# Finer-grained start of the first input projection: split first weight load, early hand-off of the first transposed block, and a longer TensorE warm-up

A Trainium2 kernel in raw Bass, reviewed for correctness before it was run.

## The reference

~~~python
import jax, jax.numpy as jnp
from jax import lax
import numpy as np
D_MODEL = 1024
BATCH = 1
SEQ = 256
DEPTH = 1
D_MIX = D_MODEL
HEAD_DIM = 64
MLSTM_HEADS = (D_MIX // 2) // HEAD_DIM
MOBA_HEADS = (D_MIX // 2) // HEAD_DIM
MLSTM_WIDTH = MLSTM_HEADS * HEAD_DIM
MOBA_WIDTH = MOBA_HEADS * HEAD_DIM
MLSTM_CHUNK = 128
CONV_WIDTH = 4
MOBA_BLOCK = 256
MOBA_TOPK = 3
MOBA_Q_CHUNK = 64
N_EXPERTS = 32
TOP_K = 4
D_FF = D_MODEL
SWIGLU_LIMIT = 7.0
SWIGLU_ALPHA = 1.702
PLE_DIM = 256
RMS_EPS = 1e-6
PROJ_COLS = 4 * MLSTM_WIDTH + 2 * MLSTM_HEADS + 3 * MOBA_WIDTH
kernel_name = "hymba_mlstm_moba_moe_block"
def rmsnorm(x, g):
    xf = x.astype(jnp.float32)
    y = xf * lax.rsqrt(jnp.mean(xf * xf, axis=-1, keepdims=True) + RMS_EPS)
    return (y * g.astype(jnp.float32)).astype(x.dtype)
def alibi_slopes(n_heads):
    return jnp.exp2(-8.0 * jnp.arange(1, n_heads + 1, dtype=jnp.float32) / n_heads)
def causal_conv_silu(u, w, b):
    K = w.shape[0]
    S = u.shape[1]
    up = jnp.pad(u, ((0, 0), (K - 1, 0), (0, 0)))
    y = b + up[:, 0:S] * w[0]
    for j in range(1, K):
        y = y + up[:, j:j + S] * w[j]
    return jax.nn.silu(y)
def mlstm_chunkwise(q, k, v, i_pre, f_pre):
    B, H, S, Dh = q.shape
    L = MLSTM_CHUNK
    NC = S // L
    lf = jax.nn.log_sigmoid(f_pre.astype(jnp.float32))
    def to_chunks(a):
        a = a.astype(jnp.float32)
        return jnp.moveaxis(a.reshape(a.shape[:2] + (NC, L) + a.shape[3:]), 2, 0)
    xs = (to_chunks(q), to_chunks(k), to_chunks(v), to_chunks(i_pre), to_chunks(lf))
    causal = jnp.tril(jnp.ones((L, L), dtype=bool))
    def step(carry, inp):
        C, n, m = carry
        q_, k_, v_, i_, f_ = inp
        b = jnp.cumsum(f_, axis=-1)
        logD = b[..., :, None] - b[..., None, :] + i_[..., None, :]
        logD = jnp.where(causal, logD, -jnp.inf)
        inter = b + m[..., None]
        m_t = jnp.maximum(inter, jnp.max(logD, axis=-1))
        Dm = jnp.exp(logD - m_t[..., None])
        sc_inter = jnp.exp(inter - m_t)
        s = jnp.einsum('bhtd,bhsd->bhts', q_, k_) * Dm
        num = jnp.einsum('bhts,bhsd->bhtd', s, v_) + sc_inter[..., None] * jnp.einsum('bhvk,bhtk->bhtv', C, q_)
        den = jnp.sum(s, axis=-1) + sc_inter * jnp.einsum('bhk,bhtk->bht', n, q_)
        h = num / jnp.maximum(jnp.abs(den), jnp.exp(-m_t))[..., None]
        bL = b[..., -1]
        logw = bL[..., None] - b + i_
        m_new = jnp.maximum(bL + m, jnp.max(logw, axis=-1))
        w = jnp.exp(logw - m_new[..., None])
        decay = jnp.exp(bL + m - m_new)
        C_new = decay[..., None, None] * C + jnp.einsum('bhs,bhsv,bhsk->bhvk', w, v_, k_)
        n_new = decay[..., None] * n + jnp.einsum('bhs,bhsk->bhk', w, k_)
        return (C_new, n_new, m_new), h
    init = (jnp.zeros((B, H, Dh, Dh), jnp.float32), jnp.zeros((B, H, Dh), jnp.float32),
            jnp.zeros((B, H), jnp.float32))
    _, hs = lax.scan(step, init, xs)
    return jnp.moveaxis(hs, 0, 2).reshape(B, H, S, Dh)
def moba_attention(q, k, v):
    B, H, S, Dh = q.shape
    BS = MOBA_BLOCK
    Qc = MOBA_Q_CHUNK
    S_pad = -(-S // BS) * BS
    q = q.astype(jnp.float32)
    pad = ((0, 0), (0, 0), (0, S_pad - S), (0, 0))
    k = jnp.pad(k.astype(jnp.float32), pad)
    v = jnp.pad(v.astype(jnp.float32), pad)
    NB = S_pad // BS
    n_sel = min(MOBA_TOPK, NB)
    kb = k.reshape(B, H, NB, BS, Dh)
    vb = v.reshape(B, H, NB, BS, Dh)
    kmean = jnp.mean(kb, axis=3)
    slopes = alibi_slopes(H)
    blk_ids = jnp.arange(NB)
    in_blk = jnp.arange(BS)
    gather = jax.vmap(jax.vmap(lambda blocks, idx: blocks[idx]))
    def one_chunk(c):
        t0 = c * Qc
        qc = lax.dynamic_slice_in_dim(q, t0, Qc, axis=2)
        pos_q = t0 + jnp.arange(Qc)
        own = t0 // BS
        gate = jnp.einsum('bhqd,bhnd->bhqn', qc, kmean)
        gate = jnp.where(blk_ids < own, gate, -jnp.inf)
        _, sel = lax.top_k(gate, n_sel)
        sel_valid = sel < own
        ks = gather(kb, sel)
        vs = gather(vb, sel)
        s_sel = jnp.einsum('bhqd,bhqjkd->bhqjk', qc, ks)
        pos_sel = sel[..., None] * BS + in_blk
        dist_sel = (pos_q[:, None, None] - pos_sel).astype(jnp.float32)
        s_sel = s_sel - slopes[:, None, None, None] * dist_sel
        s_sel = jnp.where(sel_valid[..., None], s_sel, -jnp.inf)
        k_own = lax.dynamic_index_in_dim(kb, own, axis=2, keepdims=False)
        v_own = lax.dynamic_index_in_dim(vb, own, axis=2, keepdims=False)
        s_own = jnp.einsum('bhqd,bhkd->bhqk', qc, k_own)
        dist_own = pos_q[:, None] - (own * BS + in_blk)[None, :]
        s_own = s_own - slopes[:, None, None] * dist_own.astype(jnp.float32)
        s_own = jnp.where(dist_own >= 0, s_own, -jnp.inf)
        scores = jnp.concatenate([s_sel.reshape(B, H, Qc, n_sel * BS), s_own], axis=-1)
        probs = jax.nn.softmax(scores, axis=-1)
        p_sel = probs[..., :n_sel * BS].reshape(B, H, Qc, n_sel, BS)
        p_own = probs[..., n_sel * BS:]
        return (jnp.einsum('bhqjk,bhqjkd->bhqd', p_sel, vs)
                + jnp.einsum('bhqk,bhkd->bhqd', p_own, v_own))
    outs = lax.map(one_chunk, jnp.arange(S // Qc))
    return jnp.moveaxis(outs, 0, 2).reshape(B, H, S, Dh)
def moe_ffn(h, w_router, b_router, w_gu, b_gu, w_dn, b_dn):
    B, S, D = h.shape
    t = h.reshape(B * S, D)
    logits = (t @ w_router + b_router).astype(jnp.float32)
    top_vals, top_idx = lax.top_k(logits, TOP_K)
    wts = jax.nn.softmax(top_vals, axis=-1)
    gates = jnp.sum(jax.nn.one_hot(top_idx, N_EXPERTS, dtype=jnp.float32) * wts[..., None], axis=1)
    y = jnp.zeros((B * S, D), jnp.float32)
    for e in range(N_EXPERTS):
        hu = t @ w_gu[e] + b_gu[e]
        glu = jnp.minimum(hu[:, :D_FF], SWIGLU_LIMIT)
        lin = jnp.clip(hu[:, D_FF:], -SWIGLU_LIMIT, SWIGLU_LIMIT)
        act = glu * jax.nn.sigmoid(SWIGLU_ALPHA * glu) * (lin + 1.0)
        y = y + gates[:, e:e + 1] * (act @ w_dn[e] + b_dn[e])
    return y.reshape(B, S, D)
def setup_inputs(seed: int = 0) -> dict:
    key = jax.random.key(seed)
    ks = jax.random.split(key, 24)
    L = DEPTH
    def nrm(k, shape, scale):
        return jax.random.normal(k, shape, jnp.float32) * scale
    return {
        "x": nrm(ks[0], (BATCH, SEQ, D_MODEL), 1.0),
        "p": nrm(ks[1], (DEPTH, BATCH, SEQ, PLE_DIM), 1.0),
        "mix_norm_g": 1.0 + nrm(ks[2], (L, D_MODEL), 0.02),
        "w_in": nrm(ks[3], (L, D_MODEL, PROJ_COLS), D_MODEL ** -0.5),
        "conv_w": nrm(ks[4], (L, CONV_WIDTH, 2 * MLSTM_WIDTH), CONV_WIDTH ** -0.5),
        "conv_b": nrm(ks[5], (L, 2 * MLSTM_WIDTH), 0.02),
        "igate_b": nrm(ks[6], (L, MLSTM_HEADS), 0.1),
        "fgate_b": jnp.linspace(3.0, 6.0, MLSTM_HEADS, dtype=jnp.float32) + nrm(ks[7], (L, MLSTM_HEADS), 0.1),
        "mlstm_head_g": 1.0 + nrm(ks[8], (L, MLSTM_HEADS, HEAD_DIM), 0.02),
        "q_norm_g": 1.0 + nrm(ks[9], (L, HEAD_DIM), 0.02),
        "k_norm_g": 1.0 + nrm(ks[10], (L, HEAD_DIM), 0.02),
        "w_out": nrm(ks[11], (L, D_MIX, D_MODEL), D_MIX ** -0.5),
        "ffn_norm_g": 1.0 + nrm(ks[12], (L, D_MODEL), 0.02),
        "w_router": nrm(ks[13], (L, D_MODEL, N_EXPERTS), D_MODEL ** -0.5),
        "b_router": nrm(ks[14], (L, N_EXPERTS), 0.01),
        "w_gate_up": nrm(ks[15], (L, N_EXPERTS, D_MODEL, 2 * D_FF), D_MODEL ** -0.5),
        "b_gate_up": nrm(ks[16], (L, N_EXPERTS, 2 * D_FF), 0.02),
        "w_down": nrm(ks[17], (L, N_EXPERTS, D_FF, D_MODEL), D_FF ** -0.5),
        "b_down": nrm(ks[18], (L, N_EXPERTS, D_MODEL), 0.02),
        "ple_norm_g": 1.0 + nrm(ks[19], (L, D_MODEL), 0.02),
        "w_ple_gate": nrm(ks[20], (L, D_MODEL, D_MODEL), D_MODEL ** -0.5),
        "w_ple_proj": nrm(ks[21], (L, PLE_DIM, D_MODEL), PLE_DIM ** -0.5),
    }
def reference(x, p, mix_norm_g, w_in, conv_w, conv_b, igate_b, fgate_b, mlstm_head_g,
              q_norm_g, k_norm_g, w_out, ffn_norm_g, w_router, b_router, w_gate_up,
              b_gate_up, w_down, b_down, ple_norm_g, w_ple_gate, w_ple_proj):
    B, S, _ = x.shape
    Wm, Hm, Wb, Hb = MLSTM_WIDTH, MLSTM_HEADS, MOBA_WIDTH, MOBA_HEADS
    splits = [2 * Wm, 3 * Wm, 4 * Wm, 4 * Wm + Hm, 4 * Wm + 2 * Hm,
              4 * Wm + 2 * Hm + Wb, 4 * Wm + 2 * Hm + 2 * Wb]
    def heads(a, n):
        return a.reshape(B, S, n, HEAD_DIM).transpose(0, 2, 1, 3)
    scale = HEAD_DIM ** -0.5
    for l in range(DEPTH):
        h = rmsnorm(x, mix_norm_g[l])
        u = h @ w_in[l]
        ml_qk, ml_v, ml_o, ml_i, ml_f, mb_q, mb_k, mb_v = jnp.split(u, splits, axis=-1)
        ml_qk = causal_conv_silu(ml_qk, conv_w[l], conv_b[l])
        q_m = heads(ml_qk[..., :Wm], Hm) * scale
        k_m = heads(ml_qk[..., Wm:], Hm)
        v_m = heads(ml_v, Hm)
        i_pre = (ml_i + igate_b[l]).transpose(0, 2, 1)
        f_pre = (ml_f + fgate_b[l]).transpose(0, 2, 1)
        h_m = mlstm_chunkwise(q_m, k_m, v_m, i_pre, f_pre)
        h_m = rmsnorm(h_m, mlstm_head_g[l][:, None, :])
        h_m = h_m.transpose(0, 2, 1, 3).reshape(B, S, Wm) * jax.nn.sigmoid(ml_o.astype(jnp.float32))
        q_b = rmsnorm(heads(mb_q, Hb), q_norm_g[l]) * scale
        k_b = rmsnorm(heads(mb_k, Hb), k_norm_g[l])
        v_b = heads(mb_v, Hb)
        h_b = moba_attention(q_b, k_b, v_b).transpose(0, 2, 1, 3).reshape(B, S, Wb)
        mix = jnp.concatenate([h_m, h_b], axis=-1).astype(x.dtype) @ w_out[l]
        x = x + mix.astype(x.dtype)
        y = moe_ffn(rmsnorm(x, ffn_norm_g[l]), w_router[l], b_router[l], w_gate_up[l],
                    b_gate_up[l], w_down[l], b_down[l])
        x = x + y.astype(x.dtype)
        g = jax.nn.sigmoid((rmsnorm(x, ple_norm_g[l]) @ w_ple_gate[l]).astype(jnp.float32))
        x = x + (g * (p[l] @ w_ple_proj[l]).astype(jnp.float32)).astype(x.dtype)
    return x
_drawn_inputs = setup_inputs
def setup_inputs(seed=0):
    import zlib
    import numpy as np
    out = dict(_drawn_inputs(seed))
    spreads = {}
    factors = {'igate_b': 64.0,
     'q_norm_g': 4.822,
     'b_gate_up': 5.928,
     'b_down': 6.833,
     'ple_norm_g': 46.166}
    for name, (base, spread) in spreads.items():
        noise = np.random.default_rng([zlib.crc32(name.encode()), seed]).standard_normal(out[name].shape)
        drawn = base * np.exp(spread * noise) if base else spread * noise
        out[name] = __import__('jax').numpy.asarray(drawn.astype(out[name].dtype))
    for name, factor in factors.items():
        out[name] = (out[name] * factor).astype(out[name].dtype)
    return out
~~~

## The kernel before

This version passed the check below.

Parts that the change does not touch are left out, as marked.

~~~python
from contextlib import ExitStack
import concourse.bass as bass
from concourse import mybir
F32 = mybir.dt.float32
I32 = mybir.dt.int32
U32 = mybir.dt.uint32
ALU = mybir.AluOpType
ACT = mybir.ActivationFunctionType
AX = mybir.AxisListType
P = 128
EPS = 1e-6
LIMIT = 7.0
ALPHA = 1.702
TOP_K = 4
MASKED = -1.0e30
RING = 11
X_SLOT = 10
SLOTS = 64
def hybrid_layer(nc, x, p, mix_norm_g, w_in, conv_w, conv_b, igate_b, fgate_b, mlstm_head_g, q_norm_g,
                 k_norm_g, w_out, ffn_norm_g, w_router, b_router, w_gate_up, b_gate_up, w_down, b_down,
                 ple_norm_g, w_ple_gate, w_ple_proj, out):
    S, D = x.shape[1:]
    H, DH = mlstm_head_g.shape[1:]
    E = w_router.shape[2]
    PLE = p.shape[3]
    K = D // P
    TT = S // P
    W = H * DH
    CONV = conv_w.shape[1]
    PAIRS = E // 2
    NB = 512
    HALVES = D // NB
    IG = 4 * W
    MB = IG + 2 * H
    SECTIONS = [MB, MB + W, MB + 2 * W, 0, W, 2 * W, 3 * W]
    CHUNK_QK, CHUNK_WO_B, CHUNK_WO_A = 3, 7, 8
    J_NORM, J_VB, J_QK, J_V, J_O = 0, 4, 6, 14, 16
    JOB_CHUNK = [0, 0, 1, 1, 2, 2, 3, 3, 3, 3, 4, 4, 4, 4, 5, 5, 6, 6]
    JOBS = len(JOB_CHUNK)
    MOE0 = 9
    PRE_SLOT = [0, 1, 2, 3, 4, 5, 0, 1, 2]
    MOE_SLOT = [3, 4, 5, 6, 0, 9, 1, 7, 2, 8, X_SLOT]
    LATE = 16 * 7
    GATE_STEPS = 10
    POST = 7
    CONSTS = 13
    PER_PAIR = 12
    PER_PASS = PER_PAIR * PAIRS
    PLE_PAIR = 12
    BIAS_PAIR = 5
    NEXT_PAIR = 13
    PLE_AT = PER_PAIR * PLE_PAIR + 5
    POSITIONS = PER_PASS + 1
    FINALS = 2
    TRI = P + S
    ROWS = 10
    QUADS = TT * HALVES
    ROUNDS = PAIRS
    assert S == 2 * P and D == 2 * NB and W == NB and 2 * DH == P and PLE == 2 * P and E == 32
    assert RING == len(MOE_SLOT) and X_SLOT == RING - 1
    UP0, UP1, DOWN0, DOWN1 = [(0, 0, c) for c in range(4)], [(0, 1, c) for c in range(4)], [(1, 0, 0), (1, 0, 1)], [(1, 1, 0), (1, 1, 1)]
    STREAM = UP0 + UP1[0:1] + DOWN0 + UP1[1:4] + DOWN1
    LAST_STREAM = UP0 + UP1 + DOWN0 + DOWN1
    CHUNKS = [(pair,) + part for pair in range(PAIRS) for part in (LAST_STREAM if pair == PAIRS - 1 else STREAM)]
    assert len(CHUNKS) == PER_PASS
    AT = CHUNKS[:PLE_AT] + [None] + CHUNKS[PLE_AT:]
    HALVED = [RING, POSITIONS - 1]
    SLOT_OF = []
    for n in range(POSITIONS + FINALS):
        if n < RING:
            SLOT_OF.append(MOE_SLOT[n])
        else:
            idle = {s: max(i for i in range(n) if SLOT_OF[i] == s) for s in MOE_SLOT
                    if s != X_SLOT and (n <= PLE_AT or s != SLOT_OF[PLE_AT])}
            SLOT_OF.append(min(idle, key=idle.get))
    X3_SLOT = SLOT_OF[POSITIONS - 6]
    SPLIT = [MOE_SLOT.index(8), MOE_SLOT.index(X_SLOT), MOE_SLOT.index(2)]
    assert X3_SLOT not in (SLOT_OF[PLE_AT], *SLOT_OF[POSITIONS:])
    ctx = ExitStack()
    with ctx:
        def sb(name, shape, dt=F32):
            return ctx.enter_context(nc.sbuf_tensor(name, shape, dt))
        def sem(name):
            return ctx.enter_context(nc.semaphore(name))
        hu = ctx.enter_context(nc.psum_tensor("hu", [P, 4, NB], F32))
        po = ctx.enter_context(nc.psum_tensor("po", [P, 2, NB], F32))
        aux = ctx.enter_context(nc.psum_tensor("aux", [P, 2, NB], F32))
# ... lines 88 to 122 left out
        CONST_SLOT = 9
# ... lines 124 to 131 left out
        VX = TT * H * (DH + 1)
# ... lines 133 to 159 left out
        xg = num_xg[:, VX:VX + K * P].rearrange("p (k s) -> p k s", k=K)
        onehot = num_xg[:, NB:NB + S].rearrange("p (t e s) -> p t e s", t=TT, e=2)
        gatesT = num_xg[64:64 + E, NB + S:NB + 2 * S]
        ghot = early[:, 0:2 * S].rearrange("p (t e r s) -> p t e r s", t=TT, e=2, r=2)
        ghotT = early[:, 2 * S:4 * S].rearrange("p (e t) -> p e t", e=2)
        junk = early[:, 2816:2816 + NB]
        x2T = num_xg[:, 0:K * S].rearrange("p (t k s) -> p t k s", t=TT, k=K)
        lpart = early[:, 2048:2048 + S]
        eq = early[:, 2304:2304 + S].rearrange("p (t e k) -> p t e k", t=TT, e=E)
        xg0 = early[:, 2048:2048 + K * P].rearrange("p (k s) -> p k s", k=K)
        out_s = [num_xg[:, 0:NB], early[:, 4 * S:4 * S + NB]]
        pT = ple_s[:, TT - 1, D - NB:D].rearrange("p (k s) -> p k s", s=S)
        lin2 = ring[:, X3_SLOT, 0:TT * D].rearrange("p (t d) -> p t d", t=TT)
        y_junk = early[:, 2560:2560 + NB]
        x3T = ring[:, X3_SLOT, TT * D:TT * D + K * S].rearrange("p (k s) -> p k s", k=K)
        zeros = early[:, 0:P]
        sq_junk = early[:, 2 * S:2 * S + D]
        const_ready = sem("const_ready")
        zero_ready = sem("zero_ready")
        zeros_ready = sem("zeros_ready")
        forget_sel = sem("forget_sel")
        count_consts = sem("count_consts")
        x_loaded = [sem(f"x_loaded{t}") for t in range(TT)]
        wr_loaded = sem("wr_loaded")
        rows_loaded = sem("rows_loaded")
        mix_loaded = sem("mix_loaded")
        first_loaded = sem("first_loaded")
        second_loaded = sem("second_loaded")
        third_loaded = sem("third_loaded")
        rowb_ps = sem("rowb_ps")
        small_loaded = sem("small_loaded")
        late_loaded = sem("late_loaded")
        wo_ps = sem("wo_ps")
        wo_half = sem("wo_half")
        half_added = sem("half_added")
        ring_full = [sem(f"ring_full{i}") for i in range(RING)]
        chunk_done = sem("chunk_done")
        job_ps = sem("job_ps")
        gpart_ps = sem("gpart_ps")
        gpart_ready = sem("gpart_ready")
        ss_ready = sem("ss_ready")
        sum_ready = sem("sum_ready")
        part_summed = sem("part_summed")
        root_warm = sem("root_warm")
        root_ready = sem("root_ready")
        rstd_ready = sem("rstd_ready")
        post_act = sem("post_act")
        post_sq = sem("post_sq")
        xq_ps = sem("xq_ps")
        xq_ready = sem("xq_ready")
        wr_ready = sem("wr_ready")
        lpart_ps = sem("lpart_ps")
        lpart_ready = sem("lpart_ready")
        logit_ps = sem("logit_ps")
        route = sem("route")
        mask_ready = sem("mask_ready")
        negtop_ready = sem("negtop_ready")
        gates_ready = sem("gates_ready")
        pos_ps = sem("pos_ps")
        cols_ps = sem("cols_ps")
        cols_ready = sem("cols_ready")
        xs_ready = sem("xs_ready")
        xT_ps = sem("xT_ps")
        hT_act = sem("hT_act")
        hT_dve = sem("hT_dve")
        gate_ps = sem("gate_ps")
        gate_step = sem("gate_step")
        gate_act = sem("gate_act")
        gcol_ps = sem("gcol_ps")
        acol_ready = sem("acol_ready")
        emc_ready = sem("emc_ready")
        conv_step = sem("conv_step")
        qk_ready = sem("qk_ready")
        v_ready = sem("v_ready")
        sq_ready = sem("sq_ready")
        nstat = sem("nstat")
        nroot = sem("nroot")
        normed_ready = sem("normed_ready")
        normT_ps = sem("normT_ps")
        bqT_ready = sem("bqT_ready")
        vb_ready = sem("vb_ready")
        og_ready = sem("og_ready")
        ogg_ready = sem("ogg_ready")
        negm_stored = sem("negm_stored")
        negbc_loaded = sem("negbc_loaded")
        mscore_ps = sem("mscore_ps")
        expo_ready = sem("expo_ready")
        dmat_ready = sem("dmat_ready")
        dmask_ready = sem("dmask_ready")
        smat_ready = sem("smat_ready")
# ... lines 250 to 304 left out
        stored = sem("stored")
        w_in_k = w_in[0].rearrange("(p k) n -> p k n", k=K)
        w_out_k = w_out[0].rearrange("(k p) n -> p k n", p=P)
        w_pg_k = w_ple_gate[0].rearrange("(k p) n -> p k n", p=P)
# ... lines 309 to 313 left out
        out_dst = out[0].rearrange("(t p) d -> p t d", p=P)
        def slot(n, width, parts):
            return ring[:, PRE_SLOT[n], 0:parts * width].rearrange("p (k n) -> p k n", n=width)
        def wait_chunk(eng, n):
# ... lines 318 to 344 left out
        def last_of_chunk(j):
            return j + 1 == JOBS or JOB_CHUNK[j + 1] != JOB_CHUNK[j]
        def done_job(j, ins):
            ins.then_inc(chunk_done if last_of_chunk(j) else job_ps, 1)
# ... lines 349 to 354 left out
            return pair + 1 + (pair >= NEXT_PAIR)
        def gathers(pair):
            return 2 + 2 * selections(pair - 1) if pair else 2
        QUAD_BANKS = [hu[:, 2, :], hu[:, 3, :], po[:, 0, :], po[:, 1, :]]
        def moe_slot(m):
            return arena[:, 0:4096] if SLOT_OF[m] == X_SLOT else ring[:, SLOT_OF[m], :]
        def gated(expert):
            return num_xg[:, VX:VX + NB] if expert == E - 1 else early[:, 3072:3072 + NB]
        X3_BANKS = [po[:, 1, :], hu[:, 0, :], hu[:, 2, :], hu[:, 3, :]]
        LAST_BANKS = [aux[:, 0, :], aux[:, 1, :], hu[:, 1, :], po[:, 0, :]]
        FIN = [(0, 0, NB), (1, 0, NB), (2, 0, NB), (3, 0, NB // 2), (3, NB // 2, NB)]
        def fin_bank(q, lo, hi):
            return (po[:, 1, :] if lo else LAST_BANKS[q])[:, lo:hi]
        def out_bank(q, lo):
            return po[:, 0, :] if lo else hu[:, q, :]
        def quad(buf, q):
            return buf[:, q // HALVES, (q % HALVES) * NB:(q % HALVES + 1) * NB]
        xt_d = nc.dram_tensor("xt_scratch", (P, TT, D), F32).ap()
        negm_d = nc.dram_tensor("negm_scratch", (H, S), F32).ap()
        block = ctx.enter_context(nc.Block())
        @block.sync
        def _(sp):
            sp.dma_start(xt[:, 0, :], x_src[:, 0, :]).then_inc(x_loaded[0], 16)
            def load(n, dst, src):
                if n >= 6:
                    sp.wait_ge(chunk_done, n - 6 + 1)
                sp.dma_start(dst, src).then_inc(ring_full[PRE_SLOT[n]], 16)
            for k, loaded in ((0, first_loaded), (2, second_loaded), (4, third_loaded)):
                sp.dma_start(slot(0, NB, K)[:, k:k + 2, :], w_in_k[:, k:k + 2, SECTIONS[0]:SECTIONS[0] + NB]).then_inc(loaded, 16)
            sp.dma_start(xt[:, 1, :], x_src[:, 1, :]).then_inc(x_loaded[1], 16)
            load(0, slot(0, NB, K)[:, 6:K, :], w_in_k[:, 6:K, SECTIONS[0]:SECTIONS[0] + NB])
            sp.wait_ge(zero_ready, 2)
            sp.dma_start(w_if[:, :, 0:2 * H], w_in_k[:, :, IG:IG + 2 * H]).then_inc(small_loaded, 16)
            for n in range(1, len(SECTIONS)):
                load(n, slot(n, NB, K), w_in_k[:, :, SECTIONS[n]:SECTIONS[n] + NB])
                if n == 5:
                    sp.dma_start(pt_in[:], p_src).then_inc(late_loaded, 16)
                    sp.dma_start(g_head[:], mlstm_head_g[0].rearrange("h d -> (h d)")
                                 .rearrange("(o n) -> o n", o=1).to_broadcast([P, W])).then_inc(late_loaded, 16)
                    sp.dma_start(g_perm[:], ffn_norm_g[0].rearrange("(q k) -> q k", k=K)).then_inc(late_loaded, 16)
                    sp.dma_start(brb[:], b_router.to_broadcast([P, E])).then_inc(late_loaded, 16)
            load(CHUNK_WO_B, slot(CHUNK_WO_B, D, 4), w_out_k[:, 4:8, :])
            sp.wait_ge(gate_step, GATE_STEPS)
            sp.dma_start(w_r[:], w_router[0].rearrange("(k p) e -> p k e", p=P)).then_inc(wr_loaded, 16)
            for j in range(2):
                sp.dma_start(bias[32 * j:32 * j + E, :], b_gate_up[0][:, j * D:(j + 1) * D]).then_inc(late_loaded, 16)
            sp.dma_start(bias[64:64 + E, :], b_down[0]).then_inc(late_loaded, 16)
            sp.wait_ge(negm_stored, 16)
            sp.dma_start(negbc.rearrange("p h s -> p (h s)"), negm_d.rearrange("h s -> (h s)").rearrange("(o n) -> o n", o=1)
                         .to_broadcast([P, H * S])).then_inc(negbc_loaded, 16)
            load(CHUNK_WO_A, slot(CHUNK_WO_A, D, 4), w_out_k[:, 0:4, :])
            def load_position(m):
                dst = moe_slot(m)
                full = ring_full[SLOT_OF[m]]
                if AT[m] is None:
                    sp.dma_start(w_pp, w_pp_k).then_inc(full, 16)
# ... lines 411 to 414 left out
                if m == RING:
                    sp.dma_start(dst[:, D:2 * D], src[:, D:2 * D]).then_inc(half_loaded, 16)
                elif m == POSITIONS - 2:
                    sp.dma_start(dst[:, 0:2 * D], src[:, 0:2 * D]).then_inc(down_half, 16)
                    sp.dma_start(dst[:, 2 * D:4 * D], src[:, 2 * D:4 * D]).then_inc(full, 16)
                elif m in HALVED:
                    sp.dma_start(dst[:, 0:2 * D], src[:, 0:2 * D]).then_inc(half_loaded, 16)
                else:
# ... lines 423 to 437 left out
            def refill(ps, m):
                if m == RING:
                    sp.wait_ge(half_done, ps * 3 + 1)
                    load_columns(m, 0, D, refill_quarter)
                    sp.wait_ge(half_done, ps * 3 + 2)
                elif m == RING + 1:
                    sp.wait_ge(half_done, ps * 3 + 3)
                    load_columns(m, 0, 2 * D, next_half)
# ... lines 446 to 455 left out
            FREED = {3: 4, 4: 5, 5: 6, 6: 7, 0: 7, 1: 8}
            for m in range(RING):
                if MOE_SLOT[m] in FREED:
                    sp.wait_ge(chunk_done, FREED[MOE_SLOT[m]])
                    load_position(m)
                elif MOE_SLOT[m] == CONST_SLOT:
                    sp.wait_ge(dmask_ready, H)
                    sp.wait_ge(ogg_ready, TT)
                    load_position(m)
                    sp.wait_ge(mscore_ps, H // 2)
                    load_columns(SPLIT[0], 2 * D, 4 * D, part_loaded[0])
                elif MOE_SLOT[m] == 7:
                    sp.wait_ge(hm_ready, 2)
                    load_position(m)
                    load_columns(SPLIT[1], 2 * D, 4 * D, part_loaded[1])
                elif MOE_SLOT[m] == 2:
                    sp.wait_ge(wo_half, 1)
                    load_columns(m, 0, 2 * D, part_loaded[2])
                    sp.wait_ge(chunk_done, MOE0)
                    load_columns(m, 2 * D, 4 * D, ring_full[2])
                elif MOE_SLOT[m] == 8:
                    load_columns(m, 0, 2 * D, ring_full[8])
                else:
# ... lines 479 to 579 left out
        def _(pe):
            mm = nc.tensor.matmul
            tr = nc.tensor.transpose
            def evacuated(j):
                if j < J_VB:
                    pe.wait_ge(normed_ready, j - J_NORM + 1)
                elif j < J_QK:
                    pe.wait_ge(vb_ready, j - J_VB + 1)
                elif j < J_V:
                    pe.wait_ge(conv_step, CONV * (j - J_QK + 1))
                elif j < J_O:
                    pe.wait_ge(v_ready, j - J_V + 1)
                else:
                    pe.wait_ge(og_ready, j - J_O + 1)
            def job(j):
# ... lines 595 to 598 left out
                if JOB_CHUNK[j - 1] != n:
                    wait_chunk(pe, n)
                if j < J_QK or j >= J_V:
                    tt = j % 2
                    for k in range(K):
                        last = mm(bank, hT[:, k, tt * P:(tt + 1) * P], slot(n, NB, K)[:, k, :],
                                  start=(k == 0), stop=(k == K - 1))
                else:
                    ct = (j - J_QK) % 4
                    for k in range(K):
                        last = mm(bank[:, 0:S], slot(n, NB, K)[:, k, ct * P:(ct + 1) * P], hT[:, k, :],
                                  start=(k == 0), stop=(k == K - 1))
                done_job(j, last)
            def w_out_part(q, ks, lo=0, hi=NB):
                tt, b = divmod(q, HALVES)
                bank = out_bank(q, lo)
                for k in ks:
                    n = CHUNK_WO_B if k >= 4 else CHUNK_WO_A
                    last = mm(bank[:, lo:hi], mixT[:, k, tt * P:(tt + 1) * P],
                              slot(n, D, 4)[:, k % 4, b * NB + lo:b * NB + hi], start=(k == 4), stop=(k == 3))
                return last
            def keep_warm(bank, count):
                for j in range(count):
                    tr(bank[:, j % 4 * P:(j % 4 + 1) * P], ident[:], ident[:])
            pe.wait_ge(zeros_ready, 1)
            for j in range(7):
                mm(hu[:, 1, j % 4 * P:(j % 4 + 1) * P], zeros, zeros, start=True, stop=True)
            pe.wait_ge(const_ready, 2)
            def raw_transposes(tt):
                pe.wait_ge(x_loaded[tt], 16)
                for k in range(K):
                    last = tr(QUAD_BANKS[2 * tt + k // 4][:, (k % 4) * P:(k % 4 + 1) * P], xt[:, tt, k:D:K], ident[:])
                    if k % 4 == 3:
                        last.then_inc(xT_ps, 1)
            def raw_job(tt, ks):
                for k in ks:
                    last = mm(hu[:, tt, :], rawT[:, k, tt * P:(tt + 1) * P], slot(0, NB, K)[:, k, :], start=(k == 0),
                              stop=(k == K - 1), skip_group_check=True)
                return last
            raw_transposes(0)
            for k in range(4):
                pe.wait_ge(hT_act, k + 1)
                if k == 0:
                    pe.wait_ge(first_loaded, 16)
                elif k == 2:
                    pe.wait_ge(second_loaded, 16)
                raw_job(0, [k])
            pe.wait_ge(hT_dve, 1)
            pe.wait_ge(third_loaded, 16)
            raw_job(0, range(4, 6))
            raw_transposes(1)
            wait_chunk(pe, 0)
            done_job(0, raw_job(0, range(6, K)))
            for tt in range(TT):
                pe.wait_ge(rstd_ready, tt + 1)
                last = mm(hu[:, 3, tt * P:(tt + 1) * P], stat[:, 16 + tt:17 + tt].to_broadcast([P, P]), ident[:], start=True, stop=True)
            last.then_inc(rowb_ps, 1)
            pe.wait_ge(hT_act, 8)
            pe.wait_ge(hT_dve, 2)
            pe.wait_ge(small_loaded, 16 * 3)
            for k in range(K):
                c = 32 * (k % 4)
                last = mm(aux[c:c + 32, 1, 0:S], w_if[:, k, :], rawT[:, k, :], start=(k < 4), stop=(k >= 4),
                          skip_group_check=True)
            last.then_inc(gpart_ps, 1)
            pe.wait_ge(rows_loaded, 16 * 8)
            for k in range(K):
                last = tr(hu[:, 2, k * ROWS:(k + 1) * ROWS], rows[:, k * P:(k + 1) * P], ident[0:ROWS, 0:ROWS])
            last.then_inc(cols_ps, 1)
            raw_job(1, range(0, 2))
            pe.wait_ge(gpart_ready, 2)
            pe.wait_ge(const_ready, 6)
            pe.wait_ge(forget_sel, 4)
            mm(aux[0:E + H, 0, 0:S], sel_part[:], gpart, start=True, stop=True).then_inc(gate_ps, 1)
            done_job(1, raw_job(1, range(2, K)))
            def norm_transposes(i):
                pe.wait_ge(normed_ready, i + 1)
                if i >= 2:
                    pe.wait_ge(bqT_ready, i - 1)
                elif i == 0:
                    pe.wait_ge(gate_step, GATE_STEPS)
                for j in range(4):
# ... lines 681 to 698 left out
            def moba_scores(i):
# ... lines 700 to 703 left out
                for tt, (lo, hi) in enumerate(((0, P), (P, TRI))):
                    for h in (2 * i, 2 * i + 1):
                        r = head_rows(h)
                        q, k = bqT[r, h // 2, :], bqT[r, 4 + h // 2, :]
                        last = mm(po[:, h % 2, lo:hi], q[:, tt * P:(tt + 1) * P], k[:, 0:hi - lo], start=True, stop=True)
                last.then_inc(bscore_ps, 1)
            def moba_transposes(h):
# ... lines 711 to 720 left out
            def moba_values(i):
# ... lines 722 to 727 left out
                for tt, (lo, hi) in enumerate(((0, S), (S, TRI))):
                    for h in (2 * i, 2 * i + 1):
                        last = mm(bank[head_rows(h), tt * P:S], vb[:, tt, h * DH:(h + 1) * DH], dmat[:, h % 2, lo:hi],
                                  start=(tt == 0), stop=(tt == 1), skip_group_check=True)
                last.then_inc(bo_ps, 1)
# ... lines 733 to 742 left out
            def mlstm_scores(i):
# ... lines 744 to 749 left out
                for lo in (0, P):
                    for h in (2 * i, 2 * i + 1):
                        r = head_rows(h)
                        q, k = qkT[r, h // 2, :], qkT[r, 4 + h // 2, :]
                        last = mm(po[:, h % 2, 2 * lo:2 * lo + S - lo], k[:, lo:lo + P], q[:, lo:S], start=True, stop=True)
                last.then_inc(mscore_ps, 1)
            def mlstm_num(h):
# ... lines 757 to 764 left out
                bank = aux[:, h % 2, :]
                mm(bank[:, 0:n], s[:, 0:P], vx[:, 0, h, :], start=True, stop=True)
                mm(bank[:, n:2 * n], s[:, P:S], vx[:, 0, h, :], start=True, stop=False)
                mm(bank[:, n:2 * n], s[:, S:TRI], vx[:, 1, h, :], start=False, stop=True).then_inc(num_ps, 1)
            def output_transposes(grp, bank):
                pe.wait_ge(hm_ready, grp + 1)
# ... lines 771 to 815 left out
            def logit_parts(tt, ks=range(K)):
                for k in ks:
                    c = 32 * (k % 4)
                    last = mm(aux[c:c + E, tt, 0:P], w_r[:, k, :], x2T[:, tt, k, :], start=(k < 4),
                              stop=(k >= 4), skip_group_check=True)
                return last
            def logits(tt):
                pe.wait_ge(lpart_ready, tt + 1)
                mm(aux[:, tt, P:P + E], lpart[:, tt * P:(tt + 1) * P], sel_part[:, 0:E], start=True, stop=True).then_inc(logit_ps, 1)
            def gather_part(tt, ks):
                for k in ks:
                    last = mm(hu[:, 2 + k // 4, (k % 4) * P:(k % 4 + 1) * P], h2[:, tt, k * P:(k + 1) * P],
                              onehot[:, tt, :, :].rearrange("p e s -> p (e s)"), start=(tt == 0 and k % 4 == 0), stop=(tt == 1),
                              skip_group_check=True)
                return last
            def counts_here():
                pe.wait_ge(mask_ready, 1)
                pe.wait_ge(count_consts, 3)
                pe.wait_ge(hmT_ready, 2)
                mm(po[:, 0, 0:E], before[:], mask[:, 0, :], start=True, stop=True).then_inc(pos_ps, 1)
            pe.wait_ge(y_done, 1)
            quad_transposes(0, hu[:, 0, :])
# ... lines 838 to 861 left out
            logit_parts(1, range(6, K)).then_inc(lpart_ps, 1)
            mm(po[:, 1, 0:E], ones[:], mask[:, 0, :], start=True, stop=False, skip_group_check=True)
            pe.wait_ge(onehot_ready, 1)
            logits(1)
            pe.wait_ge(xs_ready, TT + 1)
            gather_part(0, range(0, 6))
            pe.wait_ge(mask_ready, 2)
            mm(po[:, 1, 0:E], before[:], mask[:, 1, :], start=False, stop=True, skip_group_check=True).then_inc(pos_ps, 1)
            gather_part(0, range(6, K))
            pe.wait_ge(onehot_ready, 2)
# ... lines 872 to 874 left out
            def gather_half(c, bank):
                for k in range(4 * c, 4 * c + 4):
                    for tt in range(TT):
                        last = mm(bank[:, (k % 4) * P:(k % 4 + 1) * P], h2[:, tt, k * P:(k + 1) * P],
                                  onehot[:, tt, :, :].rearrange("p e s -> p (e s)"), start=(tt == 0), stop=(tt == TT - 1))
                last.then_inc(xg_ps, 1)
            def scatter_expert(q, e, bank, more=False):
                tt, n = divmod(q, HALVES)
                r = slice(n * SLOTS, (n + 1) * SLOTS)
                return mm(bank, ghotT[r, e, tt * P:(tt + 1) * P], out_s[e][r, :], start=(e == 0), stop=(e == 1 and not more))
            def scatter(tt, biases):
                for e in range(2):
                    for n in range(HALVES):
                        last = scatter_expert(HALVES * tt + n, e, aux[:, n, :], biases)
                if biases:
                    for n in range(HALVES):
                        last = mm(aux[:, n, :], gatesT[:, tt * P:(tt + 1) * P], bias[64:64 + E, n * NB:(n + 1) * NB],
                                  start=False, stop=True)
                last.then_inc(scatter_ps, 1)
# ... lines 894 to 899 left out
            def ple(q):
                tt, n = divmod(q, HALVES)
                for k in range(PLE // P):
                    last = mm(aux[:, n, :], pT[:, k, tt * P:(tt + 1) * P], w_pp[:, k, n * NB:(n + 1) * NB],
                              start=(k == 0), stop=(k == PLE // P - 1))
                last.then_inc(ple_ps, 1)
            def expert_rows(part, expert):
                return sel_part[32 * part:32 * part + E, expert:expert + 1].to_broadcast([E, SLOTS])
            def up_bias(e, expert, first):
                for b in range(2):
                    for n in range(HALVES):
                        mm(hu[n * SLOTS:(n + 1) * SLOTS, 2 * e + b, :], expert_rows(b, expert),
                           bias[32 * b:32 * b + E, n * NB:(n + 1) * NB], start=first, stop=False, skip_group_check=True)
            def up_block(e, rows_of, w, k, first, halves=range(2)):
                for b in halves:
                    for n in range(HALVES):
                        o = k % 2 * 2 * D + b * D + n * NB
                        last = mm(hu[n * SLOTS:(n + 1) * SLOTS, 2 * e + b, :], rows_of[:, k, e * SLOTS:(e + 1) * SLOTS],
                                  w[:, o:o + NB], start=first, stop=(k == K - 1), skip_group_check=True)
                return last
# ... lines 920 to 923 left out
            def gate_rows():
                for tt in range(TT):
                    last = mm(aux[64:64 + E, 0, tt * P:(tt + 1) * P], gates[:, tt, :], ident[:], start=True, stop=True)
                last.then_inc(gatesT_ps, 1)
            def ghot_transposes():
# ... lines 929 to 933 left out
            def down_rows(expert, h, w, bank, fs):
                for f in fs:
                    for n in range(HALVES):
                        o = f * D + n * NB
                        actT = gated(expert).rearrange("p (f s) -> p f s", s=P)
                        last = mm(bank[n * SLOTS:(n + 1) * SLOTS, :], actT[:, f, h * SLOTS:(h + 1) * SLOTS], w[:, o:o + NB],
                                  start=(h == 0 and f == 0), stop=(h == 1 and f == 3), skip_group_check=True)
                return last
            pe.wait_ge(npass_ready, 1)
            npass = pe.value_load(npass_i[0:1, 0:1], min_val=1, max_val=S // SLOTS)
            with pe.Fori(0, npass) as ps:
                for pair in range(PAIRS):
                    pairs = ps * PAIRS
                    experts = ps * (2 * PAIRS)
                    def up_chunk(e, c):
# ... lines 949 to 955 left out
                        rows_of = xg if pair else xg0
                        first = c == 0 and (e == 1 or pair == 0)
                        if m == 0:
                            for b in range(2):
# ... lines 960 to 964 left out
                        up_block(e, rows_of, w, 2 * c + 1, False).then_inc(chunk_done, 1)
                        if c == 2 and e == 0 and pair == 0:
                            up_bias(0, 0, False)
                    def down_chunk(e, h, bank):
# ... lines 969 to 1116 left out
        def _(dve):
            v = nc.vector
            v.memset(zeros, 0.0).then_inc(zeros_ready, 1)
            def rstd(i):
                dve.wait_ge(root_ready, i + 1)
# ... lines 1122 to 1126 left out
            for tt in range(TT):
                dve.wait_ge(xT_ps, 2 * tt + 2)
                v.tensor_tensor(rawT[:, 4:K, tt * P:(tt + 1) * P], QUAD_BANKS[2 * tt + 1].rearrange("p (k t) -> p k t", k=4),
                                g_mix[:, 4:K].rearrange("p (k o) -> p k o", o=1).to_broadcast([P, 4, P]), ALU.mult)\
# ... lines 1131 to 1315 left out
            def exponents(h):
                d = decays[:, h % 4, :]
                if h == 0:
                    dve.wait_ge(negbc_loaded, 16)
                elif h == 2:
                    dve.wait_ge(bo_ps, H // 2)
                v.tensor_scalar(d[:, 0:S], negbc[:, h, :], acol[:, 0, h:h + 1], 0.0, ALU.add, ALU.min).then_inc(expo_ready, 1)
# ... lines 1323 to 1333 left out
            for i in range(H // 2):
                for h in (2 * i, 2 * i + 1):
                    if i == 3 and h == 6:
                        mlstm_output(0)
                    weighted_scores(h)
# ... lines 1339 to 1390 left out
            with dve.Fori(0, npass) as ps:
                for pair in range(PAIRS):
# ... lines 1393 to 1427 left out
                    if pair == 1:
                        dve.wait_ge(keep_ready, ps * 2 + 1)
                        for tt in range(TT):
# ... lines 1431 to 1436 left out
                            for n in range(HALVES):
# ... lines 1438 to 1441 left out
                                v.scalar_tensor_tensor(out=xq, in0=x2, scalar=stat[:, 8 + TT + tt:9 + TT + tt], in1=xq,
                                                       op0=ALU.mult, op1=ALU.add).then_inc(y_done, 1)
                    elif pair:
                        for tt in range(TT):
                            dve.wait_ge(scatter_ps, ps * (TT * ROUNDS) + ((pair - 1) * TT + tt + 1))
# ... lines 1447 to 1486 left out
                if i == 0:
                    dve.wait_ge(ple_ready, npass * QUADS)
                v.tensor_tensor(quad(xs, q)[:, lo:hi], quad(lin2, q)[:, lo:hi], quad(ple_s, q)[:, lo:hi], ALU.mult)\
                 .then_inc(fin_step, 1)
                dve.wait_ge(fin_step, 2 * i + 1)
                v.tensor_tensor(quad(xs, q)[:, lo:hi], quad(xs, q)[:, lo:hi], quad(xt, q)[:, lo:hi], ALU.add).then_inc(fin_step, 1)
        @block.scalar
        def _(act):
            a = nc.scalar
            def root(i, src, wait):
                if wait:
                    act.wait_ge(sum_ready, i - 1)
                a.activation(stat[:, 8 + i:9 + i], src, ACT.Sqrt, scale=1.0 / D, bias=eps_t[:]).then_inc(root_ready, 1)
            act.dma_start(g_mix[:], mix_norm_g[0].rearrange("(p k) -> p k", k=K)).then_inc(mix_loaded, 16)
            act.dma_start(ig_bias[:], igate_b.rearrange("o h -> h o")).then_inc(small_loaded, 16)
            act.dma_start(fg_bias[E:E + H, :], fgate_b.rearrange("o h -> h o")).then_inc(small_loaded, 16)
            act.wait_ge(const_ready, 1)
            a.activation(emc[:, 0, 0:1], eps_t[:], ACT.Sqrt).then_inc(root_warm, 1)
            act.wait_ge(zero_ready, 1)
            act.dma_start(rows[1:2, :], ple_norm_g).then_inc(rows_loaded, 16)
            act.dma_start(rows[2:2 + CONV, :], conv_w[0]).then_inc(rows_loaded, 16)
            act.dma_start(rows[6:7, :], conv_b).then_inc(rows_loaded, 16)
            for r, g in ((7, q_norm_g), (8, k_norm_g)):
                for c in range(2):
                    act.dma_start(rows[r:r + 1, c * DH:(c + 1) * DH], g).then_inc(rows_loaded, 16)
            act.dma_start(rows[9:10, :], ffn_norm_g).then_inc(rows_loaded, 16)
            def raw_half(tt):
                act.wait_ge(xT_ps, 2 * tt + 1)
                for k in range(4):
                    a.activation(rawT[:, k, tt * P:(tt + 1) * P], QUAD_BANKS[2 * tt][:, k * P:(k + 1) * P], ACT.Copy,
                                 scale=g_mix[:, k:k + 1]).then_inc(hT_act, 1)
            def row_root(tt):
                act.wait_ge(x_loaded[tt], 16)
                if tt:
                    act.wait_ge(ss_ready, tt)
                a.activation(sq_junk[:], xt[:, tt, :], ACT.Square, accum_out=stat[:, tt:tt + 1]).then_inc(ss_ready, 1)
                act.wait_ge(ss_ready, tt + 1)
                root(tt, stat[:, tt:tt + 1], False)
            act.wait_ge(mix_loaded, 16)
            raw_half(0)
            row_root(0)
            row_root(1)
            raw_half(1)
            act.wait_ge(root_warm, 1)
            for i in range(4):
                wait_job(act, J_NORM + i)
                if i >= 2:
                    act.wait_ge(nstat, 2 * (i - 2) + 1)
                sq = sq_junk[:, i % 2 * W:(i % 2 + 1) * W]
                if i < TT:
                    act.wait_ge(rstd_ready, i + 1)
                    a.activation(sq, hu[:, i % 2, :], ACT.Square, scale=stat[:, 16 + i:17 + i]).then_inc(sq_ready, 1)
                else:
                    a.activation(sq, hu[:, i % 2, :], ACT.Square).then_inc(sq_ready, 1)
                act.wait_ge(nstat, 2 * i + 1)
                a.activation(small[:, 2 * H:3 * H], small[:, 0:H], ACT.Sqrt, scale=1.0 / DH, bias=eps_t[:]).then_inc(nroot, 1)
                if i == 0:
# ... lines 1544 to 1741 left out
_INS = ['x', 'p', 'mix_norm_g', 'w_in', 'conv_w', 'conv_b', 'igate_b', 'fgate_b', 'mlstm_head_g', 'q_norm_g',
        'k_norm_g', 'w_out', 'ffn_norm_g', 'w_router', 'b_router', 'w_gate_up', 'b_gate_up', 'w_down', 'b_down',
        'ple_norm_g', 'w_ple_gate', 'w_ple_proj']
def kernel(**inputs):
# ... lines 1746 to 1750 left out
    for name in _INS:
        a = np.ascontiguousarray(inputs[name])
        arrays[f"in_{name}"] = a
        args.append(nc.dram_tensor(f"in_{name}", a.shape, mybir.dt.from_np(a.dtype), kind="ExternalInput").ap())
    args.append(nc.dram_tensor("out_x", inputs["x"].shape, F32, kind="ExternalOutput").ap())
# ... lines 1756 to 1759 left out
~~~

## The change

The change shortens the path to the first projection matmul. The first weight piece of slot 0 is loaded as two one-block DMAs with their own semaphores, so the k = 0 matmul waits for half as many bytes. ScalarE begins scaling the first transposed block of `x` as soon as that transpose completes, signalled by `xT_first`, instead of after all four blocks of the bank. One more half-width warm-up matmul keeps TensorE busy a little longer before the real work arrives.

~~~diff
--- before.py
+++ after.py
@@ -183,8 +183,9 @@
         wr_loaded = sem("wr_loaded")
         rows_loaded = sem("rows_loaded")
         mix_loaded = sem("mix_loaded")
         first_loaded = sem("first_loaded")
+        next_loaded = sem("next_loaded")
         second_loaded = sem("second_loaded")
         third_loaded = sem("third_loaded")
         rowb_ps = sem("rowb_ps")
         small_loaded = sem("small_loaded")
@@ -218,8 +219,9 @@
         pos_ps = sem("pos_ps")
         cols_ps = sem("cols_ps")
         cols_ready = sem("cols_ready")
         xs_ready = sem("xs_ready")
+        xT_first = sem("xT_first")
         xT_ps = sem("xT_ps")
         hT_act = sem("hT_act")
         hT_dve = sem("hT_dve")
         gate_ps = sem("gate_ps")
@@ -378,10 +380,10 @@
             def load(n, dst, src):
                 if n >= 6:
                     sp.wait_ge(chunk_done, n - 6 + 1)
                 sp.dma_start(dst, src).then_inc(ring_full[PRE_SLOT[n]], 16)
-            for k, loaded in ((0, first_loaded), (2, second_loaded), (4, third_loaded)):
-                sp.dma_start(slot(0, NB, K)[:, k:k + 2, :], w_in_k[:, k:k + 2, SECTIONS[0]:SECTIONS[0] + NB]).then_inc(loaded, 16)
+            for k, end, loaded in ((0, 1, first_loaded), (1, 2, next_loaded), (2, 4, second_loaded), (4, 6, third_loaded)):
+                sp.dma_start(slot(0, NB, K)[:, k:end, :], w_in_k[:, k:end, SECTIONS[0]:SECTIONS[0] + NB]).then_inc(loaded, 16)
             sp.dma_start(xt[:, 1, :], x_src[:, 1, :]).then_inc(x_loaded[1], 16)
             load(0, slot(0, NB, K)[:, 6:K, :], w_in_k[:, 6:K, SECTIONS[0]:SECTIONS[0] + NB])
             sp.wait_ge(zero_ready, 2)
             sp.dma_start(w_if[:, :, 0:2 * H], w_in_k[:, :, IG:IG + 2 * H]).then_inc(small_loaded, 16)
@@ -622,15 +624,18 @@
                     tr(bank[:, j % 4 * P:(j % 4 + 1) * P], ident[:], ident[:])
             pe.wait_ge(zeros_ready, 1)
             for j in range(7):
                 mm(hu[:, 1, j % 4 * P:(j % 4 + 1) * P], zeros, zeros, start=True, stop=True)
+            mm(hu[:, 1, 3 * P:3 * P + P // 2], zeros, zeros[:, 0:P // 2], start=True, stop=True)
             pe.wait_ge(const_ready, 2)
             def raw_transposes(tt):
                 pe.wait_ge(x_loaded[tt], 16)
                 for k in range(K):
                     last = tr(QUAD_BANKS[2 * tt + k // 4][:, (k % 4) * P:(k % 4 + 1) * P], xt[:, tt, k:D:K], ident[:])
                     if k % 4 == 3:
                         last.then_inc(xT_ps, 1)
+                    elif tt == 0 and k == 0:
+                        last.then_inc(xT_first, 1)
             def raw_job(tt, ks):
                 for k in ks:
                     last = mm(hu[:, tt, :], rawT[:, k, tt * P:(tt + 1) * P], slot(0, NB, K)[:, k, :], start=(k == 0),
                               stop=(k == K - 1), skip_group_check=True)
@@ -639,8 +644,10 @@
             for k in range(4):
                 pe.wait_ge(hT_act, k + 1)
                 if k == 0:
                     pe.wait_ge(first_loaded, 16)
+                elif k == 1:
+                    pe.wait_ge(next_loaded, 16)
                 elif k == 2:
                     pe.wait_ge(second_loaded, 16)
                 raw_job(0, [k])
             pe.wait_ge(hT_dve, 1)
@@ -1510,10 +1517,13 @@
                 for c in range(2):
                     act.dma_start(rows[r:r + 1, c * DH:(c + 1) * DH], g).then_inc(rows_loaded, 16)
             act.dma_start(rows[9:10, :], ffn_norm_g).then_inc(rows_loaded, 16)
             def raw_half(tt):
-                act.wait_ge(xT_ps, 2 * tt + 1)
+                if tt == 0:
+                    act.wait_ge(xT_first, 1)
                 for k in range(4):
+                    if tt or k:
+                        act.wait_ge(xT_ps, 2 * tt + 1)
                     a.activation(rawT[:, k, tt * P:(tt + 1) * P], QUAD_BANKS[2 * tt][:, k * P:(k + 1) * P], ACT.Copy,
                                  scale=g_mix[:, k:k + 1]).then_inc(hT_act, 1)
             def row_root(tt):
                 act.wait_ge(x_loaded[tt], 16)
~~~

## The check

The check is the build for the chip, then a run in the instruction-level simulator with its race detector on. The run must end, and the outputs must be finite and agree with the reference within bounds. The ways it can end:

A. it passes
B. a data race: two accesses to the same memory (SBUF, PSUM or DRAM) that nothing orders, a PSUM bank conflict among them
C. a semaphore race: a wait that different increments can meet, or an increment or clear that is not ordered with a wait and can change what the wait sees
D. deadlock or hang: instructions wait on each other for ever, whether the build finds the cycle, the simulator stops, or the run times out
E. NaN or inf turns up in an output or on the way
F. wrong values: finite, but they differ from the reference by more than the check allows
G. a read of memory that was never written or still holds another tile's data, or an access out of bounds
H. the build refuses the kernel: no space, an operand or instruction that the hardware rules do not allow, or a check of the builder such as low-precision accumulation
I. the chip stops the program with an error

## The review, before the run

**Least trusted place: the `xT_first` hand-off.** For `tt == 0`, `raw_transposes` writes k = 0..3 into `QUAD_BANKS[0]`, which is `hu[:, 2, :]`. `hu` is `[P, 4, NB]` in fp32 with NB = 512, so `hu[:, 2, :]` is one 2 KiB PSUM bank. The four transposes fill columns 0:128, 128:256, 256:384 and 384:512 of that bank on all 128 partitions.

Before the change, ScalarE waited for `xT_ps` ≥ 1, which is attached to k = 3. The bank was then complete, and TensorE moved on to `hu[:, 3, :]`.

Now `act.wait_ge(xT_first, 1)` passes when transpose k = 0 completes. ScalarE then runs `a.activation(rawT[:, 0, ...], QUAD_BANKS[0][:, 0:P], ACT.Copy, ...)`. TensorE has no wait between k = 0 and k = 1, 2, 3, so it writes columns 128:512 of the same bank during that read.

The bytes are disjoint, but the bank and all four quadrants are the same. The Trainium skill's page "PSUM — Partial Sum Buffer" says a TensorE write and a ScalarE read in one bank and quadrant collide even on disjoint columns, and that ordering must be by bank, not by address.

Nothing orders the pair in either direction. The new `xT_ps` wait covers only k ≥ 1 (`if tt or k`), and TensorE's `hT_act` waits come after all eight transposes. Three back-to-back transposes are queued behind k = 0, so overlap in time is also expected.

The rest of the visible code respects this rule. `raw_half(1)` waits for the whole of `po[:, 0, :]`. `out_bank` and `fin_bank` move the second half of a split quad to another bank rather than sharing one.

**Checked and found safe**
- Weight split: the pieces 0:1, 1:2, 2:4, 4:6 plus `load(0, ...)` on 6:8 cover all eight k blocks once. TensorE waits on `first_loaded`, `next_loaded`, `second_loaded`, `third_loaded` and the slot-0 ring semaphore before the matching k. Each of the four piece semaphores receives exactly one 16.
- Slot 0 reuse: load n = 6 goes to `PRE_SLOT[6]` = 0 after `chunk_done` ≥ 1. The visible PE sequence passes `next_loaded` before it can complete that chunk.
- `raw_job(1, ...)` reads the same weights later on TensorE, so the waits already passed cover it.
- `xT_first`: one increment and one wait at 1, with no reuse.
- `xT_ps` still counts 1, 2 for `tt` = 0 and 3, 4 for `tt` = 1. ScalarE's waits are 1 and 3, and VectorE's 2 and 4 are unchanged.
- `hT_act` still gets eight increments in order, so TensorE's k + 1 and 8 waits hold.
- `rawT` block 0 data: the k = 0 transpose is complete before the read, and `mix_loaded` covers `g_mix`. The values would be right on an address-only view.
- The accumulating `raw_job(0, ...)` targets `hu[:, 0, :]`, a different bank from the transposes.
- Extra warm-up: the output is `[128, 64]` in `hu[:, 1, 384:448]`, with operands `zeros` and `zeros[:, 0:64]`. It stays in one bank, after `zeros_ready`. `raw_job(1)` later starts that bank afresh on the same engine.
- Deadlock: `xT_first` depends only on the x load and constants, so no cycle appears.
- Two more semaphores: the visible list is below the 256 on the core, of which some are reserved, although some declarations are omitted.
- Numerics: no formula changed.

The remaining doubt is whether the detector judges PSUM by bank or only by bytes. The code's own bank discipline points to bank. A repair would put the k = 0 transpose in a bank that is free at that moment, or restore the wait on the whole bank.

Chances: A 0.11, B 0.83, C 0.01, D 0.01, E 0.005, F 0.01, G 0.01, H 0.01, I 0.005

Forecast: B

## The result

The version failed with a data race.

~~~text
PsumBankConflict: PSUM bank conflict (core 0): Activation READ(hu) and the earlier PE WRITE(hu) both use PSUM bank 2, partitions 0-31, and nothing orders them: the earlier instruction is PE instruction #12 and engine Activation is only synchronized with PE instructions through #9. Two engines may not access one 2048-byte PSUM bank within the same 32-partition quadrant at the same time, reads included and whether or not their bytes overlap (here partitions 0-127 on PE and 0-127 on Activation): the bank is one single-ported RAM per partition and the hardware does not arbitrate. On trn2 the NEFF runs to completion and NRT reports TRAINIUM_NC_ERROR_TYPE_PSUM_COLLISION (NRT_EXEC_COMPLETED_WITH_ERR, code 1004), a colliding read can return corrupted data and a colliding Activation or DVE write is mostly dropped; measured for every pairing of a PE write, an Activation read or write and a DVE read or write in one block, clean across quadrants and across banks. Order the two with a semaphore wait, or put them on different banks. (neuron-cc's scheduler fences such pairs, in a pass concourse does not run; Tile serializes the accesses to each PSUM bank.)
Prior Instruction I-1441 :  PE Matmult out=[dt.float32@hu_set+1408:[[2048, 128], [1, 128]]] in=[dt.float32@ident_set:[[128, 128], [1, 128]], dt.float32@arena_set+3:[[5632, 128], [8, 128]]] start_tensor_calc=True stop_tensor_calc=True is_transpose=True tile_size=(128, 128) tile_position=(0, 0)  update:S[xT_ps]++1
Current Instruction I-6408 : ACT Activation wait:S[xT_first]>=1 out=[dt.float32@big1_set:[[2048, 128], [1, 128]]] in=[dt.float32@hu_set+1024:[[2048, 128], [1, 128]], 0, dt.float32@g_mix_set:[[8, 128], [1, 1]], 0] func=ActivationFunctionType.Copy  update:S[hT_act]++1
~~~

## The repair

A later version passed the same check. Against the failing version:

~~~diff
--- before.py
+++ after.py
@@ -624,19 +624,20 @@
                     tr(bank[:, j % 4 * P:(j % 4 + 1) * P], ident[:], ident[:])
             pe.wait_ge(zeros_ready, 1)
             for j in range(7):
                 mm(hu[:, 1, j % 4 * P:(j % 4 + 1) * P], zeros, zeros, start=True, stop=True)
             mm(hu[:, 1, 3 * P:3 * P + P // 2], zeros, zeros[:, 0:P // 2], start=True, stop=True)
             pe.wait_ge(const_ready, 2)
             def raw_transposes(tt):
                 pe.wait_ge(x_loaded[tt], 16)
                 for k in range(K):
-                    last = tr(QUAD_BANKS[2 * tt + k // 4][:, (k % 4) * P:(k % 4 + 1) * P], xt[:, tt, k:D:K], ident[:])
+                    bank = aux[:, 0, 0:P] if tt == 0 and k == 0 else QUAD_BANKS[2 * tt + k // 4][:, (k % 4) * P:(k % 4 + 1) * P]
+                    last = tr(bank, xt[:, tt, k:D:K], ident[:])
                     if k % 4 == 3:
                         last.then_inc(xT_ps, 1)
                     elif tt == 0 and k == 0:
                         last.then_inc(xT_first, 1)
             def raw_job(tt, ks):
                 for k in ks:
                     last = mm(hu[:, tt, :], rawT[:, k, tt * P:(tt + 1) * P], slot(0, NB, K)[:, k, :], start=(k == 0),
                               stop=(k == K - 1), skip_group_check=True)
                 return last
@@ -1517,19 +1518,20 @@
                 for c in range(2):
                     act.dma_start(rows[r:r + 1, c * DH:(c + 1) * DH], g).then_inc(rows_loaded, 16)
             act.dma_start(rows[9:10, :], ffn_norm_g).then_inc(rows_loaded, 16)
             def raw_half(tt):
                 if tt == 0:
                     act.wait_ge(xT_first, 1)
                 for k in range(4):
                     if tt or k:
                         act.wait_ge(xT_ps, 2 * tt + 1)
-                    a.activation(rawT[:, k, tt * P:(tt + 1) * P], QUAD_BANKS[2 * tt][:, k * P:(k + 1) * P], ACT.Copy,
+                    bank = aux[:, 0, 0:P] if tt == 0 and k == 0 else QUAD_BANKS[2 * tt][:, k * P:(k + 1) * P]
+                    a.activation(rawT[:, k, tt * P:(tt + 1) * P], bank, ACT.Copy,
                                  scale=g_mix[:, k:k + 1]).then_inc(hT_act, 1)
             def row_root(tt):
                 act.wait_ge(x_loaded[tt], 16)
                 if tt:
                     act.wait_ge(ss_ready, tt)
                 a.activation(sq_junk[:], xt[:, tt, :], ACT.Square, accum_out=stat[:, tt:tt + 1]).then_inc(ss_ready, 1)
                 act.wait_ge(ss_ready, tt + 1)
                 root(tt, stat[:, tt:tt + 1], False)
             act.wait_ge(mix_loaded, 16)
~~~

## Which parts matter

Each of these was run through the same check:

- only the part of the repair at lines 633 to 633 (from `last = tr(QUAD_BANKS[2 * tt + k // 4][:, (k % 4) * P:(k % 4 + 1) * P],`) of the failing version: read memory that it had not written, or went out of bounds ("RuntimeError: Attempt to read data for psum tensor hu (id: 1) accessed memory that's uninitialized")
- only the part of the repair at lines 1526 to 1526 (from `a.activation(rawT[:, k, tt * P:(tt + 1) * P], QUAD_BANKS[2 * tt][:, k `) of the failing version: read memory that it had not written, or went out of bounds ("RuntimeError: Attempt to read data for psum tensor aux (id: 3) accessed memory that's uninitialized")

## Why

**The fault.** `raw_transposes(0)` on TensorE writes blocks k = 0 to 3 into `QUAD_BANKS[0]`, which is `hu[:, 2, :]`. With NB = 512 in fp32 that is one 2048-byte PSUM bank: k = 0 takes columns 0:128 and k = 3 takes 384:512.

The change attached a new semaphore to the first block only: `elif tt == 0 and k == 0: last.then_inc(xT_first, 1)`. ScalarE now starts on that signal with `act.wait_ge(xT_first, 1)`, and the `xT_ps` wait is skipped for it by `if tt or k:`. The first activation of `raw_half(0)` therefore reads columns 0:128 of bank 2 while TensorE may still be writing columns 128:512 of the same bank. TensorE has no wait inside that loop; its first `hT_act` wait comes after all eight transposes.

The addresses in the message match this. The ScalarE instruction reads `hu_set+1024`, which is 2 × 512, block k = 0. The TensorE instruction writes `hu_set+1408` = 1024 + 384 from `arena_set+3`, which is block k = 3 with its input offset of 3, and it carries `S[xT_ps]++1`.

The numbers fit too. There are eight warm-up matmuls (seven in the loop and one half-width), so counting TensorE compute instructions from 1, k = 0 to 3 are #9 to #12. The message says ScalarE is synchronized through #9, which is what `xT_first` gives, while the conflict is with #12. Instructions #10 and #11 are just as unordered. Why the tool names #12 rather than #10 is not settled, and nothing depends on it.

Before the change ScalarE waited for `xT_ps` ≥ 1, raised by k = 3, ahead of every block, so all four writes to the bank preceded the read.

**The repair.** It sends the k = 0 transpose of `tt == 0` to `aux[:, 0, 0:P]`, and makes ScalarE read the block from there. The early read is now in one bank, while k = 1 to 3 are written in another. Blocks 1 to 3 are still read only after `xT_ps` ≥ 1. `xT_first` remains the ordering for the block itself, so the early hand-off is kept.

This is a cure, since the two engines no longer touch the same bank at that moment. The new bank is also handed back in order: of the printed uses, the next is the gate matmul into `aux[0:E + H, 0, 0:S]`, which TensorE issues after `pe.wait_ge(hT_act, 8)`, hence after ScalarE's read. The `job` lines that choose banks are partly left out; the passing run covers them.

Both bank lines are needed. With only the TensorE half, ScalarE read `hu` columns that nothing had written. With only the ScalarE half, it read `aux` that nothing had written. Both runs stopped on an uninitialized read.

The split weight load, `next_loaded` and the extra warm-up matmul stay in the passing version, so they have no part in the fault. Dropping `xT_first` and waiting for `xT_ps` ≥ 1 at every k would restore the old order and give up the early start (not run).

## On a chip

The fault is a hardware one by the Trainium skill's page "PSUM — Partial Sum Buffer": a TensorE write and a ScalarE read in one bank and quadrant at the same time collide even on disjoint columns, the run ends with status 1004, and the read can return wrong data. No chip run of this kernel is shown, so how often the two would overlap in time is not settled.

## The review in hindsight

The review named the fault and the letter. The deciding step was to map `QUAD_BANKS[0]` to one 2 KiB bank with numbers, then ask what TensorE was still doing when `xT_first` fired: "TensorE has no wait between k = 0 and k = 1, 2, 3, so it writes columns 128:512 of the same bank during that read."

It also did not stop at the address view. It noted that the values of block 0 would be right by bytes alone, and it judged the pair by bank.

Clearing the weight split, `xT_ps` counts and warm-up matmul was borne out, since the passing version keeps them all. Of its two suggested repairs, moving the k = 0 transpose to a free bank is the one that passed.

The one doubt left open, whether the detector goes by bank or by bytes, is answered by the message: "reads included and whether or not their bytes overlap".

## What to carry to other kernels

When a signal is moved earlier so that a consumer may start on part of a PSUM bank, check what the producer still writes into the rest of that bank. Disjoint columns do not make it safe: two engines must be ordered, or kept apart, by bank and 32-partition quadrant. One way to hand over a piece early is to put it in another bank; then check that the earlier and later uses of that bank are ordered with the hand-off, and change the writer and the reader together: in the runs above, either half alone read memory that was never written.
